# A change to a kernel

A Trainium2 kernel in raw Bass. Each change is traced through the code before it is run; then its result is given, and at the end why.

## The inputs

From the reference program:

~~~python
D_MODEL = 1024
BATCH = 1
SEQ = 1024
DEPTH = 2
DEC_BATCH = 8
DEC_SEQ = 1
PAST_LEN = 4096
PAGE_SIZE = 128
N_MIXERS = 2
N_CONV_LAYERS = (DEPTH + 1) // 2
N_ATTN_LAYERS = DEPTH // 2
CONV_WIDTH = 3
N_HEADS = 8
QK_NOPE_DIM = 128
QK_ROPE_DIM = 64
V_HEAD_DIM = 128
Q_LORA_RANK = 384
KV_LORA_RANK = 256
D_FF = 2816
ROPE_THETA = 10000.0
RMS_EPS = 1e-6
Q_BLOCK = 128
N_MOD = 6
ATTN_SCALE = (QK_NOPE_DIM + QK_ROPE_DIM) ** -0.5
kernel_name = 'hybrid_shortconv_mla_convffn_step'
~~~

The reference program's inputs, by name, type and shape:

~~~text
x_prompt: float32 [1, 1024, 1024]
x_sample: float32 [8, 1, 1024]
cache_kv_latent: float32 [1, 320, 128, 256]
cache_k_rope: float32 [1, 320, 128, 64]
state_mixconv: float32 [1, 8, 2, 1024]
state_ffnconv: float32 [2, 8, 2, 2816]
page_table: int32 [8, 32]
c_prompt: float32 [1, 1024]
c_sample: float32 [8, 1024]
mod_w: float32 [2, 1024, 6144]
mod_b: float32 [2, 6144]
norm_mix_pre: float32 [2, 1024]
norm_mix_post: float32 [2, 1024]
norm_ffn_pre: float32 [2, 1024]
norm_ffn_post: float32 [2, 1024]
sc_w_in: float32 [1, 1024, 3072]
sc_conv_w: float32 [1, 3, 1024]
sc_w_out: float32 [1, 1024, 1024]
mla_w_qa: float32 [1, 1024, 384]
mla_qa_norm: float32 [1, 384]
mla_w_qb: float32 [1, 384, 1536]
mla_w_kva: float32 [1, 1024, 320]
mla_kv_norm: float32 [1, 256]
mla_w_kvb: float32 [1, 256, 2048]
mla_w_o: float32 [1, 1024, 1024]
ffn_w_in: float32 [2, 1024, 5632]
ffn_conv_w: float32 [2, 3, 2816]
ffn_conv_b: float32 [2, 2816]
ffn_w_out: float32 [2, 2816, 1024]
~~~

## The kernel

This version passes the check below. Parts that the changes do not touch are left out, as marked.

~~~python
from contextlib import ExitStack, contextmanager
import numpy as np
import concourse.bass as bass
from concourse import mybir
F32 = mybir.dt.float32
F32R = mybir.dt.float32r
BF16 = mybir.dt.bfloat16
I32 = mybir.dt.int32
ALU = mybir.AluOpType
ACT = mybir.ActivationFunctionType
AX = mybir.AxisListType
P = 128
D = 1024
KD = D // P
TP = 1024
NS = 8
T = TP + NS
KT_TOK = TP // P
# ... lines 19 to 21 left out
PL = TP - (NU - 1) * UC
RB = UC // 4
H = 8
DN, DR, DV = 128, 64, 128
QR, KR = 384, 256
KQ, KC = QR // P, KR // P
# ... lines 28 to 42 left out
        self.slot, self.done, self.before, self.kt, self.loads = slot, done, before, kt, loads
def block_plan():
    last, loads = [0] * 9, [0] * 9
    blocks, first = [], {}
    def add(stage, slots, kts, dmas=None):
# ... lines 48 to 53 left out
    after = [4, 5] + [n % 5 for n in range(2 * KF - 2 + NU * KD * len(PARTS22))]
# ... lines 55 to 64 left out
class Tally:
# ... lines 66 to 72 left out
    def add(self, k=1):
        self.n += k
def wait(eng, sem, value):
    if isinstance(value, int) and value <= 0:
        return
    eng.wait_ge(sem, value)
# ... lines 79 to 89 left out
def build(nc, ins, outs):
# ... lines 91 to 99 left out
        at = room[0]
# ... lines 101 to 103 left out
    def at(name, shape, off, dt=F32):
        assert name not in names
        names.add(name)
        return nc.alloc_sbuf_tensor_at(name, shape, dt, offset=off, align_bytes=8)
    T4, U4 = T * 4, UC * 4
    WB = KD * P * 4
    A_H = arena(2 * KD * T4)
    A_U = arena(38528)
# ... lines 112 to 116 left out
    A_M, A_MW, A_MA = A_U, A_U + KD * T4, A_U + KD * T4 + 9 * WB
# ... lines 118 to 134 left out
    off = A_U + 2 * KD * U4 + 2 * WB
# ... lines 136 to 141 left out
        off = c0[0]
# ... lines 143 to 147 left out
    ident = small("ident", [P, P])
# ... lines 149 to 172 left out
    off = A_A + KD * U4 + 4 * U4
# ... lines 174 to 182 left out
    off = A_U
# ... lines 184 to 188 left out
    off = (off + 31) // 32 * 32
# ... lines 190 to 201 left out
    off = slots_at[1]
# ... lines 203 to 207 left out
    rope_c, rope_s = at("rope_c", [P, T], off), at("rope_s", [P, T], off + T4)
    assert off + 2 * T4 <= A_MW + 9 * WB
    off = A_MW
# ... lines 211 to 222 left out
    off = A_A + KQ * H * (DN + DR) * 4
    assert A_A - A_MA + KQ * H * (DN + DR) * 4 + 3 * T4 <= H * T4
    rsm = at("rsm", [P, T], off)
    off = A_MA
    qr = []
    for h in range(H):
        qr.append(at(f"qr{h}", [P, T], off, F32R)); off += T4
    khi, klo = at("khi", [P, TP], off, F32R), at("klo", [P, TP], off + TP * 4, F32R); off += 2 * TP * 4
    latn = at("latn", [P, KC, T], off); off += KC * T4
    kpe = at("kpe", [P, T], off); off += T4
    tabC, tabS = at("tabC", [P, T], off), at("tabS", [P, T], off + T4); off += 2 * T4
    assert off <= A_C
    p_big.append(at("p_big2", [P, TP], off - 2 * T4))
    p_small.append(at("p_small2", [P, TP // 2], off - T4))
    off = A_S
# ... lines 238 to 273 stand in the diff
    with ExitStack() as ctx:
        ps = ctx.enter_context(nc.psum_tensor("ps", [P, 8, 512], F32))
        def bank(b):
            return ps[:, b, :]
        def upset(s):
            return ps[:, 3 * s:3 * s + NU, 0:UC]
        rs, stat_b = ps[:, 2, 0:UC], ps[0:RB, 2, UC:UC + 4]
        def chunked(ap):
            return ap.rearrange("p (c n) -> p c n", c=NU)
        def sem(name):
            return ctx.enter_context(nc.semaphore(name))
# ... lines 285 to 317 left out
        rp_mm, rp_free, rp_add, rp_h, rp_r = sem("rp_mm"), sem("rp_free"), sem("rp_add"), sem("rp_h"), sem("rp_r")
        vk_mm, vk_e, ql_mm, qlat_r = sem("vk_mm"), sem("vk_e"), sem("ql_mm"), sem("qlat_r")
        tok_t, tok_e, tok_out = sem("tok_t"), sem("tok_e"), [sem("tok_out0"), sem("tok_out1")]
        s_mm, nm_ready, e_ready, p_ready = sem("s_mm"), sem("nm_ready"), sem("e_ready"), sem("p_ready")
        p_t_mm, p_t_e, pv_mm, pv_e = sem("p_t_mm"), sem("p_t_e"), sem("pv_mm"), sem("pv_e")
# ... lines 323 to 329 stand in the diff
        wv_in, ov_mm, ov_e, ov_out = sem("wv_in"), sem("ov_mm"), sem("ov_e"), sem("ov_out")
        yt_mm, yt_ea, yt_ed = sem("yt_mm"), sem("yt_ea"), sem("yt_ed")
        y_out = [sem(f"y_out{i}") for i in range(4)]
        ORD = [7, 0, 6, 1, 5, 2, 4, 3]
        UNITS = H * KT_TOK
# ... lines 335 to 341 left out
        def score_ps(n):
            if q_tile(n) >= 4:
                b = 2 * (n // 2 % 2)
                return ps[:, b:b + 2, :].rearrange("p b n -> p (b n)")[:, 0:(q_tile(n) + 1) * P]
            return bank(4)[:, 0:(q_tile(n) + 1) * P]
        def p_sb(n):
            return (p_big if q_tile(n) >= 4 else p_small)[n // 2 % 3]
        def up_cols(c):
# ... lines 350 to 359 stand in the diff
            b = (j - KD) % 4
            return mod_late[b], b, 32 + 16 * ((j - KD) // 4 + 1)
        def mod_src(j):
            h, k = j // KD, j % KD
            return mod_w[h // 3][k * P:(k + 1) * P, h % 3 * MH:(h % 3 + 1) * MH]
        MOD_STEPS = {p: range(KD + 3 * i, min(KD + 3 * i + 3, 6 * KD)) for i, p in enumerate(range(2, 16))}
        MOD_PART = {j: p for p, js in MOD_STEPS.items() for j in js}
# ... lines 367 to 429 left out
        def _(sp):
            def load(n, src):
                k = blocks[n]
                wait(sp, w_done, k.before)
                sp.dma_start(w_raw[k.slot][:, 0:k.kt, :], src).then_inc(raw_ready[k.slot], 16)
            def vrows(t, r0, src):
                sp.dma_start(packs[r0:r0 + src.shape[0], t, :], src).then_inc(vec_in, 16)
            def load_mod(j):
                dst, b, _ = mod_tile(j)
                if KD <= j < KD + 4:
                    sp.wait_ge(setup_e, 3)
                    sp.wait_ge(mod_mm, KD)
                if j >= KD + 4:
                    sp.wait_ge(mod_mm, j - 3)
                sp.dma_start(dst[:], mod_src(j)).then_inc(mod_loaded[b], 16)
            sp.dma_start(c_in[0:1, :], c_prompt).then_inc(c_loaded, 16)
            sp.dma_start(c_in[1:MLANES, :], c_sample).then_inc(c_loaded, 16)
# ... lines 447 to 449 left out
            sp.dma_start(xs_in[:], x_sample).then_inc(xs_loaded, 16)
# ... lines 451 to 459 left out
            sp.dma_start(mix_in[:], state_mix.rearrange("b k d -> (b k) d")).then_inc(mix_loaded, 16)
            sp.dma_start(ffn_in[:], state_ffn.rearrange("l b k d -> (b k) l d")).then_inc(ffn_loaded, 16)
# ... lines 462 to 481 left out
            for f in range(KD):
                for u, c in enumerate((D, 2 * D, 0)):
                    n = 3 * f + u
                    if n == 0 or n == 2:
                        sp.wait_ge(mod_mm, n + 2)
                    if n == 4:
                        for j in range(KD, KD + 4):
                            load_mod(j)
                        sp.wait_ge(h_ready, NU)
                        sp.wait_ge(x_saved, 16 * NU)
# ... lines 492 to 495 left out
            sp.wait_ge(mod_mm, 6 * KD)
# ... lines 497 to 503 left out
            wait(sp, w_done, k.before)
# ... lines 505 to 508 left out
            sp.wait_ge(h_ready, 3 * NU)
            sp.dma_start(wq_raw[:].rearrange("p k h n -> p k (h n)"), w_qb.rearrange("(k p) m -> p k m", p=P)
                         ).then_inc(wq_in, 16)
            for g in range(2):
                sp.dma_start(tabC[g * DR:(g + 1) * DR, :], rope_tab[0:DR, :]).then_inc(tab_in, 16)
                sp.dma_start(tabS[g * DR:g * DR + DR // 2, :], rope_tab[DR + DR // 2:P, :]).then_inc(tab_in, 16)
                sp.dma_start(tabS[g * DR + DR // 2:(g + 1) * DR, :], rope_tab[DR:DR + DR // 2, :]).then_inc(tab_in, 16)
# ... lines 516 to 518 left out
            sp.wait_ge(qn_r, NU)
            for k in range(KC):
                sp.dma_start(kvbV[:, k], kvb_src[:, k, :, DN:DN + DV]).then_inc(kvv_in, 16)
            sp.wait_ge(nope_mm, NU * H)
            for k in range(KC):
                sp.dma_start(kvbK[:, k], kvb_src[:, k, :, 0:DN]).then_inc(kvk_in, 16)
            for h in range(H):
                for j, g in enumerate((3, 0, 2, 1)):
                    sp.wait_ge(pv_e, 4 * h + j + 1)
                    for c in range(NU):
                        t0, t1 = max(256 * g, UC * c), min(256 * g + 256, UC * (c + 1))
                        if t0 < t1:
                            sp.dma_start(act_d[c, :, h, t0 - UC * c:t1 - UC * c],
                                         oh[j % 2][:, t0 - 256 * g:t1 - 256 * g]).then_inc(head_out[j % 2], 16)
            sp.wait_ge(p_t_e, turn_items(UNITS))
            for c in range(KC):
                sp.dma_start(wv[:, c], w_kvb[c * P:(c + 1) * P, :].rearrange("p (h n) -> p h n", h=H)[:, :, DN:DN + DV]
                             ).then_inc(wv_in, 16)
            src, n = w_o.rearrange("(k p) m -> p k m", p=P), first["op"]
# ... lines 538 to 544 stand in the diff
                load(n + m, src[:, :, m * P:(m + 1) * P])
            sp.wait_ge(ov_e, 1)
            sp.dma_start(act_d[NU - 1, :, 0:H, PL:UC], ovs[:]).then_inc(ov_out, 16)
            load(n + 6, src[:, :, 6 * P:7 * P])
            sp.wait_ge(ov_out, 16)
# ... lines 550 to 552 left out
        def _(pool):
            pool.memset(ones[:], 1.0)
            pool.memset(ident[:], 0.0).then_inc(const_ready, 1)
# ... lines 556 to 562 left out
            pool.tensor_copy(ident_b[:], ident[:]).then_inc(const_ready, 1)
            stores = Tally()
            def store_g(stage, n):
                for f in range(n):
                    pool.wait_ge(g_ready, UP0[stage] + f + 1)
                    pool.dma_start(act_d[1:NU, :, f, :].rearrange("c p t -> p c t"),
                                   g_sb[f % 2][:, UC:T].rearrange("p (c t) -> p c t", c=NU - 1)).then_inc(g_out[f % 2], 16)
# ... lines 570 to 617 left out
            pool.tensor_scalar(rows16[:], rows16[:], 8, None, ALU.mult).then_inc(rows_ready, 1)
# ... lines 619 to 641 left out
            for t in range(KT_TOK + 1):
                pool.wait_ge(tok_e, t + 1)
                n = P if t < KT_TOK else NS
                dl = lat_p[t * P:(t + 1) * P, :] if t < KT_TOK else lat_s
                dp = pe_p[t * P:(t + 1) * P, :] if t < KT_TOK else pe_s
                pool.dma_start(dl, tok[t % 2][0:n, 0:KR]).then_inc(tok_out[t % 2], 16)
                pool.dma_start(dp, tok[t % 2][0:n, KR:KR + DR]).then_inc(tok_out[t % 2], 16)
# ... lines 649 to 658 stand in the diff
                gather(m)
            pool.wait_ge(s_mm, UNITS)
            pool.wait_ge(pv_mm, 4 * H)
            for m in range(3, 6):
                gather(m)
            for m in range(6, 2 * NS):
                pool.wait_ge(dpv, (m - 6) // 2 + 1)
# ... lines 666 to 668 left out
            pool.wait_ge(sc_mm, 2 * NS)
            load_act(2, 0)
            pool.wait_ge(dpv, NS)
# ... lines 672 to 686 left out
            for c in range(NU):
                for t0, n in y_tiles(c):
                    pool.wait_ge(yt_ea, yt + 1)
                    pool.wait_ge(yt_ed, yt + 1)
                    dst = y_sample if t0 == PL and c == NU - 1 else y_prompt[c * UC + t0:c * UC + t0 + n, :]
                    pool.dma_start(dst.rearrange("t (k n) -> t k n", k=KD), y_tok[yt % 4][0:n]).then_inc(y_out[yt % 4], 16)
# ... lines 693 to 706 left out
        def _(act):
# ... lines 708 to 718 left out
            for t in range(KT_TOK + 1):
                w = P if t < KT_TOK else NS
                act.wait_ge(xt_t, 2 * t + 1)
                act.activation(xT[:, 0:4, t * P:t * P + w], bank(3 + 2 * t % 3).rearrange("p (k t) -> p k t", k=4)[:, :, 0:w],
                               ACT.Copy).then_inc(xt_ea, 1)
            def mod_evac(h):
                act.wait_ge(mod_mm, KD * (h + 1))
                act.activation(mrow[h > 0][:], bank(6 + h % 2), ACT.Copy).then_inc(mod_ea, 1)
# ... lines 727 to 729 left out
            def square_x(j, m, src, tiles):
                wait(act, x_new, KD * j + m + 1 - KD * NU if j >= NU else 0)
                wait(act, sx_added, 7 * j + max(1, m - 2) if m >= 2 else 7 * j - 1 + m)
# ... lines 733 to 756 left out
            def out_tile(d, c, m):
# ... lines 758 to 768 left out
                wait(act, so_added, k + max(1, m - 2) if m >= 2 else k - 1 + m)
# ... lines 770 to 772 left out
            def act_hi_group(d, i):
                c, k0, k1 = groups_of(d)[i]
                g = AL0[DOWN[d]] + i
                hi, _, raw = act_at(d, c, k0, k1)
# ... lines 777 to 930 left out
            act.activation(chunked(kpe[:]), upset(0), ACT.Copy).then_inc(m1_e, 1)
# ... lines 932 to 934 left out
            for k in range(KQ):
                act.activation(wn_hi[:, k], wq_raw[:, k, :, 0:DN], ACT.Copy).then_inc(wn_h, 1)
# ... lines 937 to 948 left out
            def q_round(c):
                act.wait_ge(qn_t, c + 1)
                act.activation(qn_hi[:, :, up_cols(c)], q_raw[:, :, up_cols(c)], ACT.Copy).then_inc(qn_h, 1)
            def nope_out(n):
                c, h = n // H, n % H
                act.wait_ge(nope_mm, n + 1)
                act.activation(qno[:, h, up_cols(c)], bank(n % 6)[:, 0:UC], ACT.Copy, scale=SCALE).then_inc(nope_e, 1)
# ... lines 956 to 967 left out
            act.activation(wr_hi[:].rearrange("p k m n -> p k (m n)").rearrange("p k (h n) -> p k h n", h=H),
                           wq_raw[:, :, :, DN:DN + DR], ACT.Copy).then_inc(wr_h, 1)
# ... lines 970 to 976 left out
            def vk_out(j, dst):
                act.wait_ge(vk_mm, j + 1)
                src = ring(j) if len(dst.shape) == 2 else ring(j).rearrange("p (h n) -> p h n", n=DV)
                act.activation(dst, src, ACT.Copy).then_inc(vk_e, 1)
# ... lines 981 to 984 left out
            act.activation(khi[:], kpe[:, 0:TP], ACT.Copy).then_inc(kh_r, 1)
            for i in range(H // 2):
# ... lines 987 to 990 left out
                act.activation(qr[2 * i + 1][DR:P, :], rope_c[DR:P, :], ACT.Copy).then_inc(rp_h, 1)
# ... lines 992 to 998 left out
            def exp(n):
# ... lines 1000 to 1003 left out
                act.activation(p_sb(n)[:, 0:nk], score_ps(n), ACT.Exp, bias=st[:, 0, n % 4:n % 4 + 1],
                               accum_out=st[:, 1, n % 4:n % 4 + 1]).then_inc(e_ready, 1)
            def turned_out(n):
                i = q_tile(n)
                if n >= KT_TOK:
                    act.wait_ge(pv_mm, values_before(n // KT_TOK * KT_TOK))
                for item in range(i // 4 + 1):
# ... lines 1011 to 1013 left out
                    act.activation(p_t[i // 2][:, k0:k1, (i % 2) * P:(i % 2 + 1) * P],
                                   bank(5 + a % 2)[:, 0:(k1 - k0) * P].rearrange("p (k n) -> p k n", n=P),
                                   ACT.Copy).then_inc(p_t_e, 1)
            def values_out(n):
                if n >= 0 and n % KT_TOK in PV_AFTER:
                    j = values_before(n)
                    act.wait_ge(pv_mm, j + 1)
                    if j >= 2:
                        act.wait_ge(head_out[j % 2], 16 * heads_out(j))
                    act.activation(oh[j % 2][:], bank(7)[:, 0:256], ACT.Copy).then_inc(pv_e, 1)
            for n in range(UNITS + 5):
                values_out(n - 5)
                if 3 <= n < UNITS + 3:
                    turned_out(n - 3)
                if n < UNITS:
# ... lines 1029 to 1061 stand in the diff
            act.activation(wgt[:], dlt[:], ACT.Exp).then_inc(cmb_act, 1)
            hi_to(first["op"] + 2)
            act.wait_ge(ov_mm, 1)
            act.activation(ovs[:], bank(0)[:, 0:H * NS].rearrange("p (h b) -> p h b", h=H), ACT.Copy).then_inc(ov_e, 1)
            down8(2)
# ... lines 1067 to 1069 left out
        def _(dve):
            steps = Tally()
            split = [0]
            def step(ins):
                ins.then_inc(dve_step, 1)
                steps.add()
            def settle():
                dve.wait_ge(dve_step, steps())
# ... lines 1078 to 1117 left out
            def mod_finish(h):
                dve.wait_ge(mod_t, h + 1)
                for b in range(2):
                    dve.tensor_tensor(modg(h, b), bank(6 + h % 2).rearrange("p (b i g w) -> p b i g w", b=2, g=4, w=32)[:, b, :, :, 0:MLANES],
                                      modb(h, b).unsqueeze(3).to_broadcast([P, 2, 4, MLANES]), ALU.add).then_inc(mod_done, 1)
# ... lines 1123 to 1130 left out
            def newton(k, sem_, by=1):
                dst, v, w = t_inv[:, 0:k], t_var[:, 0:k], t_root[:, 0:k]
# ... lines 1133 to 1138 left out
                dve.scalar_tensor_tensor(dst, w, 1.5, dst, ALU.add, ALU.mult).then_inc(sem_, by)
            def inv_root(q):
                dve.wait_ge(stat_ready, q)
                dve.tensor_scalar(t_var[:, 0:4], stat_b, 1.0 / D, EPS, ALU.mult, ALU.add).then_inc(var_ready, 1)
# ... lines 1143 to 1146 left out
            def add_squares(n, m, dst, tiles, sem_):
                wait(dve, sem_, n + m - 1)
                dve.tensor_tensor(dst[:], (tiles[0] if m == 1 else dst)[:], tiles[m % 2][:], ALU.add).then_inc(sem_, 1)
# ... lines 1150 to 1378 left out
            def gate(stage, f, n, parity):
# ... lines 1380 to 1382 left out
                dve.tensor_tensor(chunked(g_sb[f % 2][:]), chunked(y_sb[:]), upset(parity), ALU.mult).then_inc(g_ready, 1)
# ... lines 1384 to 1443 left out
            def rsqrt_m(n, src, dim):
                k = src.shape[1]
                dve.wait_ge(statm_ready, n)
                dve.tensor_scalar(t_var[:, 0:k], src, 1.0 / dim, EPS, ALU.mult, ALU.add).then_inc(varm_ready, 1)
# ... lines 1448 to 1452 left out
            dve.wait_ge(m1_e, KC)
            dve.tensor_tensor(sqm[0][:], sqm[0][:], sqm[1][:], ALU.add).then_inc(ssm_ready, 1)
# ... lines 1455 to 1465 left out
            def q_norm(c):
                cols, s2 = up_cols(c), sqm[(c + 1) % 2]
                dve.wait_ge(m1_e, KC + 1 + (c + 1) * KQ)
# ... lines 1469 to 1487 left out
            dve.wait_ge(m1_e, KC + 1)
            step(dve.tensor_tensor(rope_c[:], kpe[:], tabC[:], ALU.mult))
            for g in range(4):
                o = 32 * (g ^ 1)
                step(dve.tensor_tensor(rope_s[o:o + 32, :], kpe[32 * g:32 * g + 32, :], tabS[32 * g:32 * g + 32, :],
# ... lines 1493 to 1500 stand in the diff
            for i in range(H // 2):
                dve.wait_ge(rp_mm, i + 1)
                step(dve.scalar_tensor_tensor(chunked(rope_c[:]), upset(0), SCALE, chunked(tabC[:]),
                                              ALU.mult, ALU.mult))
                for g in range(4):
                    o = 32 * (g ^ 1)
                    step(dve.scalar_tensor_tensor(chunked(rope_s[o:o + 32, :]), upset(0)[32 * g:32 * g + 32],
                                                  SCALE, chunked(tabS[32 * g:32 * g + 32, :]), ALU.mult, ALU.mult))
                settle()
                dve.sem_inc(rp_free, 1)
                dve.tensor_tensor(rope_c[:], rope_c[:], rope_s[:], ALU.add).then_inc(rp_add, 1)
                if i == 0:
                    dve.wait_ge(kh_r, 1)
# ... lines 1514 to 1522 stand in the diff
                step(dve.tensor_tensor(qr[2 * i + 1][0:DR, :], rope_c[DR:P, :], qr[2 * i + 1][DR:P, :].bitcast(F32),
                                       ALU.subtract))
                settle()
                dve.sem_inc(rp_r, 1)
            for t in range(KT_TOK + 1):
# ... lines 1528 to 1531 left out
                dve.tensor_copy(tok[t % 2][0:n, :], bank(t % 2)[0:n, 0:KR + DR]).then_inc(tok_e, 1)
# ... lines 1533 to 1535 left out
            dve.tensor_copy(qlat[:].rearrange("p k b h -> p k h b"),
                            ring(36)[:, 0:KC * H * NS].rearrange("p (k h b) -> p k h b", k=KC, h=H)).then_inc(qlat_r, 1)
            def top(n):
                dve.wait_ge(s_mm, n + 1)
                dve.tensor_reduce(st[:, 0, n % 4:n % 4 + 1], score_ps(n), AX.X, ALU.max, negate=True
                                  ).then_inc(nm_ready, 1)
            def norm(n):
                dve.wait_ge(e_ready, n + 1)
                step(dve.reciprocal(st[:, 2, n % 4:n % 4 + 1], st[:, 1, n % 4:n % 4 + 1]))
                settle()
                nk = (q_tile(n) + 1) * P
                dve.tensor_scalar(p_sb(n)[:, 0:nk], p_sb(n)[:, 0:nk], st[:, 2, n % 4:n % 4 + 1], None, ALU.mult
                                  ).then_inc(p_ready, 1)
            for n in range(UNITS + 1):
                if n < UNITS:
# ... lines 1551 to 1593 stand in the diff
            settle()
            step(dve.tensor_tensor(low, low, s_now[:], ALU.min))
            settle()
            step(dve.tensor_tensor(dlt[:, 0:4, :], low.unsqueeze(1).to_broadcast([NS, 4, H]), cm[:, 0, :, 0:H], ALU.subtract))
            step(dve.tensor_tensor(dlt[:, 4, :], low, s_now[:], ALU.subtract))
# ... lines 1599 to 1605 stand in the diff
            settle()
            step(dve.reciprocal(den[:, 0, :], den[:, 1, :]))
            settle()
            step(dve.tensor_tensor(w_pad[:, :, 0:H], wgt[:, 0:4, :], low.unsqueeze(1).to_broadcast([NS, 4, H]), ALU.mult))
            step(dve.tensor_tensor(wden[:, 0, :], wgt[:, 4, :], low, ALU.mult))
            settle()
            dve.sem_inc(cmb_dve, 1)
            step(dve.tensor_tensor(e_diag[:], eye.unsqueeze(2).to_broadcast([NS, NS, H]),
# ... lines 1614 to 1622 left out
            dve.tensor_copy(olat[:].rearrange("p k h b -> p k b h"),
                            bank(3)[:, 0:KC * NS * H].rearrange("p (k b h) -> p k b h", k=KC, b=NS)).then_inc(cmb_dve, 1)
# ... lines 1625 to 1628 left out
        def _(pe):
            def trans(out, in_):
                r = in_.shape[0]
                return pe.transpose(out, in_, ident[0:r, 0:r])
            def mod_product(j):
# ... lines 1634 to 1636 left out
                if k == 0:
                    wait(pe, mod_done, 2 * (h - 1))
                for g in range(8):
                    o = bank(6 + h % 2)[32 * (g % 4):32 * (g % 4) + MLANES, g // 4 * MG:(g // 4 + 1) * MG]
                    ins = pe.matmul(o, csT[:, k, :], src[:, g * MG:(g + 1) * MG], start=k == 0 and g < 4, stop=k == KD - 1,
                                    skip_group_check=True)
# ... lines 1643 to 1653 left out
            def first_stat(c):
                pe.wait_ge(sx_added, 7 * (c + 1))
                token_sums(ps[0:RB, 3, UC + 4 * c:UC + 4 * c + 4], ss3[c]).then_inc(stat_ready, 1)
# ... lines 1657 to 1659 left out
            def token_sums(out, src):
                for t in range(src.shape[1] // RB):
                    ins = pe.matmul(out[:, t:t + 1], src[:, t * RB:(t + 1) * RB], ones[:, 0:1], start=True, stop=True,
                                    skip_group_check=True)
# ... lines 1664 to 1674 left out
            for n in range(2 * (KT_TOK + 1)):
                t, half = n // 2, n % 2
# ... lines 1677 to 1766 left out
            def out_tile(d, c, m, between):
# ... lines 1768 to 1772 left out
                for n, (k0, k1) in enumerate(parts):
# ... lines 1774 to 1782 left out
                    hi, lo, _ = act_at(d, c, k0, k1)
# ... lines 1784 to 1991 left out
            for t in range(KT_TOK + 1):
                n = P if t < KT_TOK else NS
                wait(pe, tok_e, t - 1)
                for c in range(KC):
                    trans(bank(t % 2)[0:n, c * P:(c + 1) * P], latn[:, c, t * P:t * P + n])
                trans(bank(t % 2)[0:n, KR:KR + DR], kpe[0:DR, t * P:t * P + n]).then_inc(tok_t, 1)
# ... lines 1998 to 2004 left out
            pe.wait_ge(qlat_r, 1)
            pe.wait_ge(kl_r, 1)
            def scores(n):
# ... lines 2008 to 2014 left out
                out, rows = score_ps(n), slice(i * P, (i + 1) * P)
                for b in range(i // 4 + 1):
# ... lines 2017 to 2019 left out
                    if b == i // 4:
                        pe.matmul(out[:, k1 - P:k1], ident_b[:], mask_b[:], start=False, stop=False,
                                  skip_group_check=True)
                    pe.matmul(o, qr[h][:, rows], khi[:, k0:k1], start=False, stop=False)
                    ins = pe.matmul(o, qr[h][:, rows], klo[:, k0:k1], start=False, stop=True)
                ins.then_inc(s_mm, 1)
# ... lines 2026 to 2035 left out
            def values(n):
                if n >= 0 and n % KT_TOK in PV_AFTER:
# ... lines 2038 to 2041 left out
                    for k in range(2 * g + 2):
                        c = 0 if k <= 2 * g else P
                        ins = pe.matmul(bank(7)[:, c:256], v_sb[:, h, k, :], p_t[g][:, k, c:256], start=k == 0,
                                        stop=k >= 2 * g, skip_group_check=True)
                    ins.then_inc(pv_mm, 1)
            for n in range(UNITS + 4):
                if n < UNITS:
                    scores(n)
                if 3 <= n < UNITS + 3:
                    turn(n - 3)
# ... lines 2052 to 2127 stand in the diff
            pe.wait_ge(cmb_dve, 3)
            pe.wait_ge(op_e, NS)
            for k in range(KC):
                o = bank(3)[:, k * NS * H:(k + 1) * NS * H]
                pe.matmul(o, lat_row[:, k * P:(k + 1) * P], e_diag[:].rearrange("p b h -> p (b h)"), start=True, stop=False,
                          skip_group_check=True)
                for b in range(NS):
                    ins = pe.matmul(o[:, b * H:(b + 1) * H], o_part[:, b, k * P:(k + 1) * P], comb[:, b, :],
# ... lines 2136 to 2156 left out
def rope_table():
    half = DR // 2
# ... lines 2159 to 2167 left out
    arrays, ins, outs = {}, [], []
# ... lines 2169 to 2183 left out
~~~

## The check

Each version is built for the chip and then run in the instruction-level simulator with its race detector on. The run must end, and the outputs must be finite and agree with the reference within bounds. A version can fail by a data race, a semaphore race, a deadlock, NaN or inf, wrong values, a read of memory that it has not written, or a refusal by the build. The simulator fills memory that was never written with NaN and refuses most reads of bytes that still belong to an earlier tile.

## Change 1, to the kernel above

~~~diff
--- before.py
+++ after.py
@@ -238,36 +238,45 @@
     st = at("st", [P, 3, 4], off); off += 64
     qlat = at("qlat", [P, KC, NS, H], off); off += KC * 256
     q_even = at("q_even", [P, NS, H], off); off += 256
-    q_odd = at("q_odd", [P, NS, H], off); off += 256
     lats = at("lats", [P, KC, NS], off); off += KC * 32
     kpes = at("kpes", [DR, NS], off); off += 32
     lat_row = at("lat_row", [NS, KR], off); off += KR * 4
-    top_n = at("top_n", [P, NS], off); off += 32
+    top_w = at("top_w", [P, 32], off); off += 128
     den_g = at("den_g", [P, NS], off); off += 32
     s_now = at("s_now", [NS, H], off); off += 32
     assert off <= A_S + 2752
     HALF = NPG // 2
     slots_pg = [A_M, A_H, A_H + KT_TOK * D * 4, A_M + 4 * TP * 4, A_H + 4 * TP * 4, A_H + KT_TOK * D * 4 + 4 * T4]
     pg = [at(f"pg{i}", [P, HALF, KR], o) for i, o in enumerate(slots_pg)]
-    pgr = [at(f"pgr{i}", [P, HALF, DR], A_MA + i * HALF * DR * 4) for i in range(6)]
-    KTB = HALF * P * 4
-    kT_at = [A_MW, A_MA + 6 * HALF * DR * 4]
-    kT = [[at(f"kT{i}_{k}", [P, HALF * P], o + k * KTB) for k in range(KC)] for i, o in enumerate(kT_at)]
-    kTr = [at(f"kTr{i}", [P, HALF * P // 2], o + KC * KTB) for i, o in enumerate(kT_at)]
-    off = A_MW + KC * KTB + KTB // 2
-    e_sb = at("e_sb", [P, 2, 512], off); off += 4096
-    e_t = at("e_t", [P, 8, P], off); off += 4096
+    pgr = [at(f"pgr{i}", [P, HALF, DR], A_MA + i * HALF * DR * 4) for i in range(5)]
+    KB = (KR + DR) // 32
+    KTB = HALF * (KR + DR) * 4
+    q_end = A_MA + H * T4 + 2 * TP * 4 + KC * T4 + T4
+    q_bd = at("q_bd", [P, KB, NS, 4, H], q_end - KB * NS * P)
+    kT_at = [q_end - KB * NS * P - KTB, A_MW]
+    assert kT_at[0] >= A_MA + 5 * HALF * DR * 4 and q_end - KB * NS * P >= A_MA + H * T4 + 2 * TP * 4
+    kT = [at(f"kT{i}", [P, HALF, KR], o) for i, o in enumerate(kT_at)]
+    kTr = [at(f"kTr{i}", [P, HALF, DR], o + HALF * KR * 4) for i, o in enumerate(kT_at)]
+    off = A_MW + KTB
+    e_sb = [at(f"e_sb{i}", [P, 2, 4, 32], off + i * 1024) for i in range(2)]; off += 2048
+    e_t = [at(f"e_t{i}", [P, 2, 4, 32], off + i * 1024) for i in range(2)]; off += 2048
+    top_n = at("top_n", [P, NS, 32], off); off += NS * 128
+    red = at("red", [P, H], off); off += 32
+    sq_now = at("sq_now", [NS, NS, H], off); off += 256
+    assert off <= A_MW + 28672
+    off = A_MW + 28672
     o_part = at("o_part", [P, NS, KR], off); off += NS * KR * 4
     assert off <= A_MA
-    off = kT_at[1] + KC * KTB + KTB // 2
+    off = q_end - KB * NS * P
     cm = at("cm", [NS, 2, 4, 32], off); off += 1024
     dlt, wgt, wden = [at(f"w5_{i}", [NS, 5, H], off + 160 * i) for i in range(3)]; off += 480
     den, w_pad = at("den", [NS, 2, H], off), at("w_pad", [NS, 4, 32], off + 64); off += 576
-    sq_now, e_diag = at("sq_now", [NS, NS, H], off), at("e_diag", [NS, NS, H], off + 256); off += 512
+    den4, e_diag = at("den4", [NS, 4, H], off), at("e_diag", [NS, NS, H], off + 256); off += 512
     sel, comb = at("sel", [P, H], off), at("comb", [P, NS, H], off + 32); off += 288
     olat = at("olat", [P, KC, H, NS], off); off += KC * 256
     ovs = at("ovs", [P, H, NS], off); off += 256
-    off = (off + 31) // 32 * 32
+    assert off <= q_end
+    off = q_end
     wv = at("wv", [P, KC, H, DV], off); off += KC * H * DV * 4
     assert off <= A_C
     y_tok = [at(f"y_tok{i}{z}", [P, KD, T], A_H + z * KD * T4)[:, :, i * P:(i + 1) * P] for i in range(2) for z in range(2)]
@@ -323,7 +332,7 @@
         head_out = [sem("head_out0"), sem("head_out1")]
         ptab_in, rows_ready = sem("ptab_in"), sem("rows_ready")
         pg_in = [sem(f"pg_in{u}") for u in range(6)]
-        sn_mm, dec_ready, kt_mm, kt_ea, kt_ed = sem("sn_mm"), sem("dec_ready"), sem("kt_mm"), sem("kt_ea"), sem("kt_ed")
+        sn_mm, dec_ready, kt_d, qbd_ready = sem("sn_mm"), sem("dec_ready"), sem("kt_d"), sem("qbd_ready")
         sc_mm, top_ready, de_ready = sem("sc_mm"), sem("top_ready"), sem("de_ready")
         et_mm, et_e, dpv, op_e = sem("et_mm"), sem("et_e"), sem("dpv"), sem("op_e")
         cmb_pe, cmb_dve, cmb_act = sem("cmb_pe"), sem("cmb_dve"), sem("cmb_act")
@@ -350,10 +359,18 @@
             return slice(c * UC, (c + 1) * UC)
         def ring(j):
             return bank(3 + j % 5)
-        def kt_part(m, j):
-            if j < 8:
-                return kT[m % 2][j // 4][:, (j % 4) * 512:(j % 4 + 1) * 512]
-            return kTr[m % 2][:, (j - 8) * 512:(j - 7) * 512]
+        def score_bank(b):
+            return bank(b % 2)
+        def turn_bank(b):
+            return bank(2 + b % 2)
+        def value_bank(b):
+            return bank(6 + b % 2)
+        def keys(m, j):
+            z = m % 2
+            if j < KR // 32:
+                return kT[z][:, :, 32 * j:32 * j + 32]
+            j -= KR // 32
+            return kTr[z][:, :, 32 * j:32 * j + 32]
         def mod_tile(j):
             if j < KD:
                 return mod_raw[j], j // 2, 32
@@ -538,7 +555,7 @@
             sp.wait_ge(sc_mm, 2 * NS)
             for m in range(3):
                 load(n + m, src[:, :, m * P:(m + 1) * P])
-            sp.wait_ge(et_mm, 2 * NS)
+            sp.wait_ge(et_mm, NS)
             load(n + 3, src[:, :, 3 * P:4 * P])
             sp.wait_ge(cmb_pe, 3)
             for m in (4, 5):
@@ -649,10 +666,22 @@
             lat_rows = cache_lat.rearrange("a (s i) c -> (a s) (i c)", s=8)
             pe_rows = cache_pe.rearrange("a (s i) c -> (a s) (i c)", s=8)
             def gather(m):
-                for dst, table in ((pg, lat_rows), (pgr, pe_rows)):
-                    pool.indirect_dma_start(dst[m % 6][:].rearrange("p a c -> p (a c)"), None, table,
+                if m >= 5:
+                    pool.wait_ge(kt_d, m - 4)
+                for dst, table in ((pg[m % 6], lat_rows), (pgr[m % 5], pe_rows)):
+                    pool.indirect_dma_start(dst[:].rearrange("p a c -> p (a c)"), None, table,
                                             bass.IndirectOffsetOnAxis(ap=rows16[:, m:m + 1], axis=0)
                                             ).then_inc(pg_in[m % 6], 16)
+            pool.wait_ge(qlat_r, 1)
+            pool.memset(q_bd[:], 0.0).then_inc(qbd_ready, 1)
+            pool.wait_ge(qbd_ready, 1)
+            for a in range(4):
+                for u in range(4):
+                    pool.tensor_copy(q_bd[32 * a:32 * a + 32, u:KR // 32:4, :, a, :], qlat[32 * u:32 * u + 32, :, :, :])
+                for u in range(2):
+                    ins = pool.tensor_copy(q_bd[32 * a:32 * a + 32, KR // 32 + u, :, a, :], q_even[32 * u:32 * u + 32, :, :])
+            ins.then_inc(qbd_ready, 1)
+            pool.wait_ge(qbd_ready, 2)
             pool.wait_ge(s_mm, UNITS // 2)
             pool.wait_ge(pv_mm, 2 * H)
             for m in range(3):
@@ -1029,33 +1058,19 @@
                     exp(n)
             act.wait_ge(head_out[0], 48 * H)
             act.wait_ge(head_out[1], 48 * H)
-            def keys_out(m, js):
-                for j in js:
-                    u = 10 * m + j
-                    act.wait_ge(kt_mm, u + 1)
-                    act.activation(kt_part(m, j), bank(u % 4), ACT.Copy).then_inc(kt_ea, 1)
             def decode_exp(b):
                 act.wait_ge(top_ready, b + 1)
-                wait(act, et_mm, 2 * b)
-                act.activation(e_sb[:], ps[:, 4:6, :], ACT.Exp, bias=top_n[:, b:b + 1],
-                               accum_out=den_g[:, b:b + 1]).then_inc(de_ready, 1)
+                wait(act, et_mm, b - 1)
+                act.activation(e_sb[b % 2][:].rearrange("p z q j -> p (z q j)"), score_bank(b)[:, 0:256], ACT.Exp,
+                               bias=top_n[:, b, 0:1], accum_out=den_g[:, b:b + 1]).then_inc(de_ready, 1)
             def turned_e(b):
-                wait(act, dpv, b)
-                for r in range(2):
-                    act.wait_ge(et_mm, 2 * b + r + 1)
-                    act.activation(e_t[:, 4 * r:4 * r + 4, :].rearrange("p k n -> p (k n)"), bank(6), ACT.Copy
-                                   ).then_inc(et_e, 1)
-            for m in range(2 * NS + 2):
-                b = (m - 3) // 2
-                if m < 2 * NS:
-                    wait(act, sc_mm, m - 1)
-                    keys_out(m, (0, 2, 4))
-                if m % 2 and b >= 0:
-                    decode_exp(b)
-                if m < 2 * NS:
-                    keys_out(m, (6, 8))
-                if m % 2 and b >= 0:
-                    turned_e(b)
+                act.wait_ge(et_mm, b + 1)
+                wait(act, dpv, b - 1)
+                act.activation(e_t[b % 2][:].rearrange("p z q n -> p (z q n)"), turn_bank(b)[:, 0:256], ACT.Copy
+                               ).then_inc(et_e, 1)
+            for b in range(NS):
+                decode_exp(b)
+                turned_e(b)
             hi_to(first["op"])
             act_hi_group(2, 0)
             act.wait_ge(cmb_dve, 1)
@@ -1493,8 +1508,6 @@
                                        ALU.mult))
             settle()
             dve.tensor_tensor(kpe[:], rope_c[:], rope_s[:], ALU.add).then_inc(kpe_r, 1)
-            step(dve.memset(q_even[:], 0.0))
-            step(dve.memset(q_odd[:], 0.0))
             step(dve.tensor_copy(lats[:], latn[:, :, TP:T]))
             dve.wait_ge(kpe_r, 1)
             step(dve.tensor_copy(kpes[:], kpe[0:DR, TP:T]))
@@ -1514,9 +1527,8 @@
                     dve.tensor_tensor(klo[:], kpe[:, 0:TP], khi[:].bitcast(F32), ALU.subtract).then_inc(kl_r, 1)
                 dve.wait_ge(rp_add, i + 1)
                 for u in range(2):
-                    for half, dst in ((0, q_even), (1, q_odd)):
-                        step(dve.tensor_copy(dst[half * DR:(half + 1) * DR, :, 2 * i + u:2 * i + u + 1],
-                                             rope_c[u * DR:(u + 1) * DR, TP:T].unsqueeze(2)))
+                    step(dve.tensor_copy(q_even[0:DR, :, 2 * i + u:2 * i + u + 1],
+                                         rope_c[u * DR:(u + 1) * DR, TP:T].unsqueeze(2)))
                 dve.wait_ge(rp_h, i + 1)
                 step(dve.tensor_tensor(qr[2 * i][DR:P, :], rope_c[0:DR, :], qr[2 * i][0:DR, :].bitcast(F32),
                                        ALU.subtract))
@@ -1551,43 +1563,63 @@
                     top(n)
                 if n:
                     norm(n - 1)
+            def keys_turn(m):
+                s, z = m % 6, m % 2
+                dve.wait_ge(pg_in[s], 32 * (m // 6 + 1))
+                wait(dve, sc_mm, m - 1)
+                dve.transpose(kT[z][:].rearrange("p t c -> p (t c)"), pg[s][:].rearrange("p t c -> p (t c)"))
+                dve.transpose(kTr[z][:].rearrange("p t c -> p (t c)"), pgr[m % 5][:].rearrange("p t c -> p (t c)")
+                              ).then_inc(kt_d, 1)
+            def decode_top(b):
+                dve.wait_ge(sc_mm, 2 * b + 2)
+                step(dve.tensor_reduce(top_w[:, 0:1], score_bank(b)[:, 0:256], AX.X, ALU.max, negate=True))
+                settle()
+                step(dve.transpose(top_n[:, b, :], top_w[:]))
+                settle()
+                step(dve.tensor_reduce(red[:], top_n[:, b, :].rearrange("p (a h) -> p h a", h=H), AX.X, ALU.min))
+                settle()
+                step(dve.tensor_copy(top_w[:].rearrange("p (a h) -> p a h", h=H),
+                                     red[:].unsqueeze(1).to_broadcast([P, 4, H])))
+                settle()
+                dve.transpose(top_n[:, b, :], top_w[:]).then_inc(top_ready, 1)
+            dve.wait_ge(s_mm, UNITS)
+            step(dve.memset(top_w[:], 0.0))
+            keys_turn(0)
             dve.wait_ge(e_ready, UNITS)
             dve.wait_ge(p_t_e, turn_items(UNITS))
+            dve.wait_ge(pv_mm, 4 * H)
             dve.wait_ge(pv_e, 4 * H)
-            step(dve.memset(ps[:, 4:6, :], 0.0))
-            step(dve.memset(bank(7), 0.0))
-            step(dve.memset(w_pad[:], 0.0))
+            step(dve.memset(ps[:, 6:8, 0:KR], 0.0))
             step(dve.tensor_reduce(sel[:], ident[:].rearrange("p (g w) -> p w g", w=32)[:, 0:H, :], AX.X, ALU.add))
             settle()
             dve.sem_inc(dec_ready, 1)
             eye = ident[0:NS, 0:NS]
             dve.wait_ge(sn_mm, 1)
-            step(dve.tensor_tensor(sq_now[:], bank(6)[0:NS, 0:NS * H].rearrange("p (b h) -> p b h", h=H),
+            step(dve.tensor_tensor(sq_now[:], bank(4)[0:NS, 0:NS * H].rearrange("p (b h) -> p b h", h=H),
                                    eye.unsqueeze(2).to_broadcast([NS, NS, H]), ALU.mult))
             settle()
             step(dve.tensor_reduce(s_now[:], sq_now[:].rearrange("p b h -> p h b"), AX.X, ALU.add, negate=True))
             settle()
             dve.sem_inc(dec_ready, 1)
-            for m in range(2 * NS + 2):
-                b = (m - 3) // 2
-                if m % 2 and b >= 0:
-                    dve.wait_ge(sc_mm, 2 * b + 2)
-                    dve.tensor_reduce(top_n[:, b:b + 1], ps[:, 4:6, :].rearrange("p k n -> p (k n)"), AX.X, ALU.max,
-                                      negate=True).then_inc(top_ready, 1)
-                if m < 2 * NS:
-                    wait(dve, sc_mm, m - 1)
-                    for j in (1, 3, 5, 7, 9):
-                        u = 10 * m + j
-                        dve.wait_ge(kt_mm, u + 1)
-                        dve.tensor_copy(kt_part(m, j), bank(u % 4)).then_inc(kt_ed, 1)
-                if m % 2 == 0 and m >= 4:
-                    dve.wait_ge(dpv, b + 1)
-                    dve.tensor_copy(o_part[:, b, :], bank(7)[:, 0:KR]).then_inc(op_e, 1)
+            def part_out(b):
+                dve.wait_ge(dpv, b + 1)
+                dve.tensor_copy(o_part[:, b, :], value_bank(b)[:, 0:KR]).then_inc(op_e, 1)
+            keys_turn(1)
+            for b in range(NS):
+                if b < NS - 1:
+                    keys_turn(2 * b + 2)
+                decode_top(b)
+                if b < NS - 1:
+                    keys_turn(2 * b + 3)
+                if b:
+                    part_out(b - 1)
             lo_to(first["op"])
-            dve.wait_ge(dpv, NS)
-            dve.tensor_copy(o_part[:, NS - 1, :], bank(7)[:, 0:KR]).then_inc(op_e, 1)
+            part_out(NS - 1)
             dve.wait_ge(cmb_pe, 1)
             step(dve.tensor_copy(cm[:].rearrange("p z g w -> p (z g w)"), bank(0)[0:NS, 0:2 * P]))
+            settle()
+            step(dve.tensor_reduce(den4[:].rearrange("p g h -> p (g h)"),
+                                   cm[:, 1].rearrange("p g (a h) -> p g h a", h=H), AX.X, ALU.add))
             settle()
             low = den[:, 0, :]
             step(dve.tensor_reduce(low, cm[:, 0].rearrange("p g w -> p w g")[:, 0:H, :], AX.X, ALU.min))
@@ -1599,7 +1631,7 @@
             settle()
             dve.sem_inc(cmb_dve, 1)
             dve.wait_ge(cmb_act, 1)
-            step(dve.tensor_tensor(wden[:, 0:4, :], wgt[:, 0:4, :], cm[:, 1, :, 0:H], ALU.mult))
+            step(dve.tensor_tensor(wden[:, 0:4, :], wgt[:, 0:4, :], den4[:], ALU.mult))
             step(dve.tensor_copy(wden[:, 4, :], wgt[:, 4, :]))
             settle()
             step(dve.tensor_reduce(den[:, 1, :], wden[:].rearrange("p g h -> p h g"), AX.X, ALU.add))
@@ -2052,76 +2084,53 @@
                 values(n - 4)
             pe.wait_ge(pv_e, 4 * H)
             pe.wait_ge(p_t_e, turn_items(UNITS))
-            def keys_turn(m):
-                s = m % 6
-                pe.wait_ge(pg_in[s], 32 * (m // 6 + 1))
-                for j in range(10):
-                    u = 10 * m + j
-                    if u >= 4:
-                        pe.wait_ge((kt_ea, kt_ed)[u % 2], (u - 4) // 2 + 1)
-                    for i in range(4):
-                        o = bank(u % 4)[:, i * P:(i + 1) * P]
-                        if j < 8:
-                            t, k = 4 * (j % 4) + i, j // 4
-                            ins = trans(o, pg[s][:, t, k * P:(k + 1) * P])
-                        else:
-                            t = 8 * (j - 8) + 2 * i
-                            ins = trans(o, pgr[s][:, t:t + 2, :].rearrange("p a c -> p (a c)"))
-                    ins.then_inc(kt_mm, 1)
             def decode_scores(m):
                 b, z = m // 2, m % 2
-                pe.wait_ge(kt_ea, 5 * (m + 1))
-                pe.wait_ge(kt_ed, 5 * (m + 1))
-                wait(pe, de_ready, b)
-                def rows(g):
-                    return bank(4 + z)[32 * g:32 * g + H, :]
-                for k in range(KC):
+                pe.wait_ge(kt_d, m + 1)
+                wait(pe, de_ready, b - 1)
+                for j in range(KB):
                     for g in range(4):
-                        pe.matmul(rows(g), qlat[:, k, b, :], kT[z][k][:, g * 512:(g + 1) * 512], start=k == 0, stop=False,
-                                  skip_group_check=True)
-                for u, q in ((0, q_even), (1, q_odd)):
-                    for g in range(4):
-                        o = rows(g).rearrange("p (a v n) -> p a v n", a=2, v=2)[:, :, u, :]
-                        ins = pe.matmul(o, q[:, b, :], kTr[z][:, g * 256:(g + 1) * 256].rearrange("p (a n) -> p a n", a=2),
-                                        start=False, stop=u == 1, skip_group_check=True)
+                        o = score_bank(b)[32 * g:32 * g + 32, z * P:(z + 1) * P]
+                        ins = pe.matmul(o, q_bd[:, j, b].rearrange("p a h -> p (a h)"), keys(m, j)[:, 4 * g:4 * g + 4, :],
+                                        start=z == 0 and j == 0, stop=j == KB - 1, skip_group_check=True)
                 ins.then_inc(sc_mm, 1)
+            pick = ident[:].rearrange("p (g a h) -> p a g h", g=4, h=H)
             def turn_e(b):
                 pe.wait_ge(de_ready, b + 1)
-                for r in range(2):
-                    wait(pe, et_e, 2 * b + r)
-                    for i in range(4):
-                        ins = trans(bank(6)[:, i * P:(i + 1) * P], e_sb[:, r, i * P:(i + 1) * P])
-                    ins.then_inc(et_mm, 1)
+                wait(pe, et_e, b - 1)
+                for i in range(8):
+                    for a in range(4):
+                        ins = pe.matmul(turn_bank(b)[32 * a:32 * a + 32, 32 * i:32 * i + 32], e_sb[b % 2][:, i // 4, i % 4, :],
+                                        pick[:, a], start=True, stop=True, skip_group_check=True)
+                ins.then_inc(et_mm, 1)
             def decode_values(b):
-                pe.wait_ge(et_e, 2 * b + 2)
-                wait(pe, op_e, b)
-                for r in range(2):
+                pe.wait_ge(et_e, b + 1)
+                wait(pe, op_e, b - 1)
+                for z in range(2):
                     for i in range(4):
                         for g in range(4):
-                            ins = pe.matmul(bank(7)[32 * g:32 * g + H, 0:KR], e_t[:, 4 * r + i, 32 * g:32 * g + H],
-                                            pg[(2 * b + r) % 6][:, 4 * g + i, :], start=r == 0 and i == 0,
-                                            stop=r == 1 and i == 3, skip_group_check=True)
+                            ins = pe.matmul(value_bank(b)[32 * g:32 * g + H, 0:KR], e_t[b % 2][:, z, i, H * g:H * g + H],
+                                            pg[(2 * b + z) % 6][:, 4 * g + i, :], start=z == 0 and i == 0,
+                                            stop=z == 1 and i == 3, skip_group_check=True)
                 ins.then_inc(dpv, 1)
             pe.wait_ge(dec_ready, 1)
             for k in range(KC):
-                pe.matmul(bank(6)[0:NS, 0:NS * H], lats[:, k, :], qlat[:, k].rearrange("p b h -> p (b h)"),
+                pe.matmul(bank(4)[0:NS, 0:NS * H], lats[:, k, :], qlat[:, k].rearrange("p b h -> p (b h)"),
                           start=k == 0, stop=False)
-            pe.matmul(bank(6)[0:NS, 0:NS * H], kpes[:], q_even[0:DR].rearrange("p b h -> p (b h)"), start=False, stop=True
+            pe.matmul(bank(4)[0:NS, 0:NS * H], kpes[:], q_even[0:DR].rearrange("p b h -> p (b h)"), start=False, stop=True
                       ).then_inc(sn_mm, 1)
             pe.wait_ge(dec_ready, 2)
-            for m in range(2 * NS + 2):
-                b = (m - 3) // 2
-                if m < 2 * NS:
-                    keys_turn(m)
-                if m % 2 and b >= 0:
-                    turn_e(b)
-                if 1 <= m <= 2 * NS:
-                    decode_scores(m - 1)
-                if m % 2 and b >= 0:
-                    decode_values(b)
-            pe.wait_ge(kt_ea, 5 * 2 * NS)
-            pe.wait_ge(kt_ed, 5 * 2 * NS)
-            trans(bank(0)[0:NS, 0:P], top_n[:])
+            pe.wait_ge(qbd_ready, 2)
+            for m in range(2):
+                decode_scores(m)
+            for b in range(NS):
+                if b < NS - 1:
+                    decode_scores(2 * b + 2)
+                turn_e(b)
+                decode_values(b)
+                if b < NS - 1:
+                    decode_scores(2 * b + 3)
+            trans(bank(0)[0:NS, 0:P], top_n[:, :, 0])
             trans(bank(0)[0:NS, P:2 * P], den_g[:]).then_inc(cmb_pe, 1)
             pe.wait_ge(cmb_dve, 2)
             trans(bank(2)[:, 0:NS], w_pad[:].rearrange("p g w -> p (g w)")).then_inc(cmb_pe, 1)
~~~

### Trace

1. The hunks in order.
- Layout: `q_odd` goes; `top_n` moves and becomes `[P, NS, 32]`; `top_w`, `q_bd`, `red`, `den4` are new; `kT`/`kTr` take the page layout; `pgr` has 5 slots; `e_sb`/`e_t` are double; `cm` to `ovs` start at `q_end - KB * NS * P`, `wv` at `q_end`.
- Semaphores: `kt_mm`, `kt_ea`, `kt_ed` become `kt_d`, `qbd_ready`. Helpers: `score_bank` 0/1, `turn_bank` 2/3, `value_bank` 6/7, `keys`.
- SP: `et_mm` wait is now NS.
- Pool: `q_bd` is built; `gather` waits on `kt_d`.
- ACT: key copies go; exp and `turned_e` work per batch.
- DVE: memsets of `q_even`, `q_odd`, `w_pad` and banks 4, 5 go; 32x32 transposes make the keys; `decode_top`, `part_out`, `den4` are new.
- PE: transposes of keys go; block-diagonal scores, `pick` matmuls and banked values come.

2. Sizes. The old `kT` groups of 512 give `HALF * P` = 2048, so HALF = 16. T4 = 4128, `KTB` = 16·320·4 = 20480, KB = 10. `q_end` is A_MA + 33024 + 8192 + 8256 + 4128 = A_MA + 53600. `q_bd` is 10·8·4·8·4 = 10240 bytes, A_MA + 43360 to 53600. `kT_at[0]` is A_MA + 22880. `pgr` ends at A_MA + 20480, so the assert holds. At A_MW: 20480 + 2048 + 2048 + 1024 + 32 + 256 = 25888, under 28672.

3. Is `q_bd` written over live data? It covers the tail of `latn` and `kpe`. Pool does `pool.wait_ge(qlat_r, 1)`. DVE issues that copy after its `tok` copies, which come from PE transposes of `latn` and `kpe`; the DVE waits there are left out. On the printed order the old contents are finished with. The `qbd_ready` waits separate the memset from the copies and the copies from the first `gather`.

4. Is `q_bd` right by index? The DVE transpose is 32x32 blocks, as the Trainium skill's VectorE page states, so `kT[z]` at partition 32a+r, column 32k+q holds channel 32k+r of row 32a+q. Pool puts `qlat[32u..]` for k into j = u+4k, block a. The output row 8a+h then is the score of row 32a+q at column q. For g = 0 and z = 1, columns 128 to 255 are four slots of the `HALF` axis, 32 rows each. The layout agrees.

5. Accumulation: `start=z == 0 and j == 0` per g, each g in its own quadrant. The PSUM page says a start clears the whole bank for the quadrant, so z = 1, j = 0 finds clear bits and overwrites; j = 1 adds. Correct.

6. Score bank reuse: for b = 2, `wait(pe, de_ready, b - 1)` is 1, so exp 0 has read bank 0, and `decode_top(0)` precedes it through `top_ready`. For b = 7 the value is 6, exp 5 done. Bank 1 is safe.

7. `decode_top`: negated maxima are turned to row 32g, the min over a gives the group maximum, spread to 32 columns and turned back; column 0 of `top_n[:, b]` is per (g, a, h). `top_w` was memset, so the first transpose reads finite data. `settle()` stands between dependent steps.

8. Turning: `pick[:, a]` selects rows 32g+8a+h; output partition 32a+j, columns 8g+h, for i = 0 to 7. `e_t[b % 2][:, z, i, H * g:H * g + H]` with page `4 * g + i` matches. ACT's `wait(act, dpv, b - 1)` protects `e_t` for b = 2.

9. Deadlock? `gather(5)` waits `kt_d` 1; `keys_turn(0)` needs `s_mm` UNITS and page 0 only. `gather(6)` waits dpv 1 and `kt_d` 2; `keys_turn(1)` has page 1. For b = 3, `keys_turn(8)` needs `gather(8)`, dpv 2, and PE has finished `decode_values(1)` before `decode_scores(6)`, without needing `kt_d` 9. The last trip skips the turns. No cycle appears.

10. Early gathers: pages 0 to 2 put `pgr` in A_MA to +12288, inside `qr0` to `qr2` (12384), while `s_mm` is at 32, heads 0 to 3 done. Closed by `pool.wait_ge(s_mm, UNITS // 2)`.

11. `w_pad` lost its memset, yet `trans(bank(2)[:, 0:NS], w_pad...)` reads all 128 columns. Who wrote columns 8 to 31? `w_pad` lies 1568 to 2080 into the `q_bd` bytes, which Pool wrote in full on 128 partitions. The data is finite, and `sel` is zero for rows with p%32 above 7; the code that forms `comb` is left out. No NaN follows from this.

12. That alias raises a question for each name after `cm`: is any written before the last score matmul reads `q_bd`? `cm`, `den4`, `wden`, `e_diag` come after `dve.wait_ge(cmb_pe, 1)`; `sq_now` was moved out to A_MW. `sel` remains. Offsets from the base of `q_bd`: 1024 + 480 + 576 + 512 = 2592, so `sel` is bytes 2592 to 2624.

13. `sel` is written by `step(dve.tensor_reduce(sel[:], ident[:]...))` before the first `dve.sem_inc(dec_ready, 1)`, that is before any decode score. In `q_bd` this is element 648 = 512 + 128 + 8: j = 2, b = 4, a = 1, h 0 to 7. The write covers all 128 partitions.

14. Which write comes last? `keys_turn(0)` stands earlier on DVE and waits `pg_in[0]` 32, and `gather(0)` is issued after `pool.wait_ge(qbd_ready, 2)`. So Pool's writes are complete first, then `sel` overwrites. PE waits `dec_ready` 1 and 2 after `settle()`, so its read is ordered after. There is no race; on every schedule PE reads the overwritten block.

15. Effect: `q_bd[p, 2, 4, 1, h]` becomes 1 where p%32 = h, else 0. For batch 4, rows 32 to 63 of each page, channels 64 to 95 of the query vanish, and unscaled channel 64+h, summed from four row blocks, is added. A quarter of that batch's scores are wrong by finite amounts, as are the softmax weights and row 4 of `y_sample`.

16. Remaining: `den4` sums a over `cm[:, 1]` with equal element counts; SP's `et_mm` NS matches one increment per batch; `wv` at `q_end` takes 8192 of the `tabC`/`tabS` bytes and SP waits `p_t_e`. PSUM banks 6 and 7 are zeroed after `pv_mm`, `pv_e` and `p_t_e`. All close.

17. The certain fault is the early write of `sel` into live `q_bd`; it is ordered and finite, so neither the race detector nor the NaN check should object. The forecast is wrong values in the sample output, with some doubt about how far one batch row moves against the bound.

Verdict before the run: it gives wrong values (chance of passing: 8 in 100).

### Result

The version read memory that it had not written, or went out of bounds.

~~~text
RuntimeError: Attempt to read data for sbuf tensor q_bd_207 (id: 164) accessed memory that's potentially conflicting with
  - sel_228 (line 107, 
~~~

## Trying a fix

Steps 12 to 14 found it: the message, cut after "line 107,", names `q_bd_207` and `sel_228`, the two overlaid tiles. `sel` must be written after the last score. Step 11's `w_pad` is the same slip: its padding gets the memset, also after the last score.

~~~diff
--- before.py
+++ after.py
@@ -556,5 +556,5 @@
             for m in range(3):
                 load(n + m, src[:, :, m * P:(m + 1) * P])
-            sp.wait_ge(et_mm, NS)
+            sp.wait_ge(dpv, NS)
             load(n + 3, src[:, :, 3 * P:4 * P])
             sp.wait_ge(cmb_pe, 3)
@@ -1590,6 +1590,7 @@
             dve.wait_ge(pv_mm, 4 * H)
             dve.wait_ge(pv_e, 4 * H)
+            dve.wait_ge(head_out[0], 48 * H)
+            dve.wait_ge(head_out[1], 48 * H)
             step(dve.memset(ps[:, 6:8, 0:KR], 0.0))
-            step(dve.tensor_reduce(sel[:], ident[:].rearrange("p (g w) -> p w g", w=32)[:, 0:H, :], AX.X, ALU.add))
             settle()
             dve.sem_inc(dec_ready, 1)
@@ -1617,4 +1618,6 @@
             part_out(NS - 1)
             dve.wait_ge(cmb_pe, 1)
+            step(dve.memset(w_pad[:], 0.0))
+            step(dve.tensor_reduce(sel[:], ident[:].rearrange("p (g w) -> p w g", w=32)[:, 0:H, :], AX.X, ALU.add))
             step(dve.tensor_copy(cm[:].rearrange("p z g w -> p (z g w)"), bank(0)[0:NS, 0:2 * P]))
             settle()
~~~

After `cmb_pe` 1 no matmul reads `q_bd`, and `settle()` orders both writes before use. Two waits guard likely reuse hazards resting on left-out lines: `head_out` before DVE writes at `A_MW`, and `dpv` NS, since `e_t` now shares 4096 bytes with `e_sb` and is read after `et_mm`. Neither wait depends on later DVE or SP work. Left-out placements, such as activation loads near `cm`, may still hide a fault. Chance of passing: 71 in 100.

The patched version passed the check.

The run confirms that writing `sel` after the scores cures the overlay; the patched version was not run on a chip. "`sel` must be written after the last score" is too strong: separate bytes would also do. "The same slip" is wrong: nothing writes `w_pad` early. Its memset, the `head_out` waits and `dpv` NS were not tested alone. Those waits are guesses at left-out lines. "`e_t` now shares 4096 bytes with `e_sb`" should not be read as an overlay: the two lie side by side, 2048 bytes each, in the range that the old `e_sb` had alone.

## Why change 1 failed

The deciding rule comes from the check above: most reads are refused when their bytes now belong to another tensor. Before the change `sel` followed `kTr`, while the queries lay in the A_S area, so its early write touched no query.

Without this check, the code shows that the read would use the overwritten block: batch 4's scores for the keys gathered on partitions 32 to 63 would be wrong.

The trace in hindsight. Steps 12 to 14 reach the cause, and their offsets, the element index and the order recount correctly. Step 15's "rows 32 to 63 of each page" is inexact: `lat_rows` puts 16 cache rows on one partition, so the keys concerned are those gathered on partitions 32 to 63. Step 17 went wrong with "The forecast is wrong values in the sample output". Its remark that neither the race detector nor the NaN check should object holds, but it left out another check printed above, that the simulator "refuses most reads of bytes that still belong to an earlier tile". The matmul is stopped before any output can be compared.

Step 11 left the same check out. It saw that `w_pad` columns 8 to 31 hold bytes Pool wrote under `q_bd`, but asked only whether they are finite; its conclusion that no NaN follows is not contradicted. The patched version writes the padding again, so its pass does not show whether that read would have been refused. Whether the stale bytes would cancel rests on the code that forms `comb`, which is left out.

To carry over. When buffers are given overlapping hand-set offsets, list for each alias its first write and the last read of the other name that covers the written bytes; if the later name is written before that read of the earlier name, and those bytes are not written again under the earlier name in between, expect this simulator, which refuses most such reads, to refuse that read as memory of another tensor, before any wrong value is compared.
